# A change to a kernel

A Trainium2 kernel in Tile for eight cores. Each change is traced through the code before it is run; then its result is given, and at the end why.

## The inputs

From the reference program:

~~~python
D_MODEL = 2048
BATCH = 1
SEQ = 512
DEPTH = 1
CHUNK = 64
ATTN_WINDOW = 128
WINDOW_CHUNKS = ATTN_WINDOW // CHUNK
HEAD_DIM = 64
N_Q_HEADS = D_MODEL // (2 * HEAD_DIM)
N_KV_HEADS = 2
Q_PER_KV = N_Q_HEADS // N_KV_HEADS
ATTN_WIDTH = N_Q_HEADS * HEAD_DIM
KV_WIDTH = N_KV_HEADS * HEAD_DIM
POOL_WINDOWS = (2, 4, 8, 16)
POOL_WIDTH = D_MODEL // 2
N_POOL_GROUPS = len(POOL_WINDOWS)
POOL_GROUP = POOL_WIDTH // N_POOL_GROUPS
IN_WIDTH = ATTN_WIDTH + 2 * KV_WIDTH + POOL_WIDTH + 2 * D_MODEL
PEER_HEADS = 8
N_KEYS = 128
N_EXPERTS = N_KEYS * N_KEYS
PEER_QUERY_DIM = 256
PEER_HALF = PEER_QUERY_DIM // 2
PEER_TOPK = 16
PEER_TOKEN_BLOCK = 128
N_MOD = 6
RMS_EPS = 1e-6
kernel_name = "chunk_causal_hybrid_swa_pool_peer_block"
_drawn_inputs = setup_float32
def setup_float32(seed: int = 0) -> dict:
    key = jax.random.key(0)
    ks = jax.random.split(key, 20)
    f32 = jnp.float32
    L, D = DEPTH, D_MODEL
    def nrm(k, shape, scale):
        return jax.random.normal(k, shape, f32) * scale
    return {
        "x": nrm(ks[0], (BATCH, SEQ, D), 1.0),
        "c": nrm(ks[1], (BATCH, D), 1.0),
        "w_ada": nrm(ks[2], (L, D, N_MOD * D), 0.5 * D ** -0.5),
        "b_ada": nrm(ks[3], (L, N_MOD * D), 0.01),
        "norm1_g": 1.0 + nrm(ks[4], (L, D), 0.05),
        "w_in": nrm(ks[5], (L, D, IN_WIDTH), D ** -0.5),
        "q_norm_g": 1.0 + nrm(ks[6], (L, HEAD_DIM), 0.05),
        "k_norm_g": 1.0 + nrm(ks[7], (L, HEAD_DIM), 0.05),
        "attn_sinks": nrm(ks[8], (L, N_Q_HEADS), 1.0),
        "pool_group_w": nrm(ks[9], (L, N_POOL_GROUPS, POOL_GROUP, POOL_GROUP), POOL_GROUP ** -0.5),
        "pool_scale": 1.0 + nrm(ks[10], (L, POOL_WIDTH), 0.1),
        "w_branch_attn": nrm(ks[11], (L, ATTN_WIDTH, D), ATTN_WIDTH ** -0.5),
        "w_branch_pool": nrm(ks[12], (L, POOL_WIDTH, D), POOL_WIDTH ** -0.5),
        "w_out": nrm(ks[13], (L, D, D), D ** -0.5),
        "norm2_g": 1.0 + nrm(ks[14], (L, D), 0.05),
        "w_query": nrm(ks[15], (L, D, PEER_HEADS * PEER_QUERY_DIM), D ** -0.5),
        "sub_keys": nrm(ks[16], (L, PEER_HEADS, 2, N_KEYS, PEER_HALF), PEER_HALF ** -0.5),
        "expert_down": nrm(ks[17], (L, N_EXPERTS, D), D ** -0.5),
        "expert_up": nrm(ks[18], (L, N_EXPERTS, D), (PEER_HEADS * PEER_TOPK) ** -0.5),
    }
def setup_float32(seed=0):
    import zlib
    import numpy as np
    out = dict(_drawn_inputs(seed))
    spreads = {}
    factors = {'b_ada': 8.0,
     'norm1_g': 6.721,
     'q_norm_g': 8.0,
     'k_norm_g': 8.0,
     'attn_sinks': 8.0,
     'pool_scale': 3.853,
     'norm2_g': 8.0,
     'w_query': 3.842,
     'sub_keys': 3.865,
     'expert_down': 4.283,
     'expert_up': 3.845}
    for name, (base, spread) in spreads.items():
        noise = np.random.default_rng([zlib.crc32(name.encode()), seed]).standard_normal(out[name].shape)
        drawn = base * np.exp(spread * noise) if base else spread * noise
        out[name] = __import__('jax').numpy.asarray(drawn.astype(out[name].dtype))
    for name, factor in factors.items():
        out[name] = (out[name] * factor).astype(out[name].dtype)
    return out
def setup_inputs():
    return {k: jnp.asarray(v).astype(jnp.bfloat16) for k, v in setup_float32(0).items()}
~~~

## The kernel

This version passes the check below. Parts that the changes do not touch are left out, as marked.

~~~python
import numpy as np
from concourse import mybir
import concourse.bass as bass
AF = mybir.ActivationFunctionType
ALU = mybir.AluOpType
AX = mybir.AxisListType
bf = mybir.dt.bfloat16
f16 = mybir.dt.float16
f32 = mybir.dt.float32
u16 = mybir.dt.uint16
RG = [list(range(8))]
EPS = 1e-6
NWT = 18
NNAT = 4
NPE = 4
def input_shard_spec():
    c8 = ("core_a", "core_b", "hbm")
    return {
        "expert_down": (None, c8, None),
        "expert_up": (None, c8, None),
        "sub_keys": (None, c8, None, None, None),
        "attn_sinks": (None, c8),
# ... lines 23 to 28 left out
def core_table():
    tab = np.zeros((8, 128, 24), np.float32)
    for r in range(8):
        w = 2 ** (r // 2 + 1)
        for k in range(4):
            tab[r, :, k] = 1.0 if 2 ** k < w else 0.0
        tab[r, :, 4] = 1.0 / w
        for t in range(16):
            tab[r, :, 8 + t] = w / min(t + 1, w)
    return tab
def kernel(tc, ins, outs):
    nc = tc.nc
    V, A, G, T, S = nc.vector, nc.scalar, nc.gpsimd, nc.tensor, nc.sync
# ... lines 42 to 44 left out
    def pace(ins, ev):
        tc.add_manual_dep(ins.ins, ev.ins.name, mybir.DependencyInfo(mybir.DependencyClass.Sync, mybir.DependencyReason.DATA),
                          reason="pace")
    def exchange(out, inp, **pat):
        with tc.collective(replica_groups=RG, shared_outs=[out], sems=1) as cc:
            (recv,) = cc.sems
            inc = cc.remote_dma_broadcast_einops(out, inp, remote_sem=recv, **pat)
            m = mark()
            cc.wait_inc(recv, inc, acquire=[out])
        return m
    def mark():
        return G.memset(P0.tile([1, 1], f32, name="mark", tag="mark", bufs=24)[:], 0.0)
    def gather(out, inp, pat):
        return exchange(out, inp, repeat=pat)
    def a2a(out, inp, pat):
        return exchange(out, inp, rearrange=pat)
    ET = mybir.EngineType
    with tc.sbuf_pool(name="p0", bufs=1) as P0, tc.psum_pool(name="ps", bufs=2) as PS:
        def acc(name="acc"):
            return PS.tile([128, 512], f32, name=name, tag="acc", bufs=4)
        def tpp(dt=bf, n=1024):
            return PS.tile([128, n], dt, name="tp", tag="tp", bufs=2)
        def smp(name="smp", shape=(128, 512)):
            return PS.tile(list(shape), f32, name=name, tag="sm", bufs=2)
        def rsqrt(out, in_, scale=1.0):
            A.activation(out=out, in_=in_, func=AF.Sqrt, bias=epst[0:out.shape[0]], scale=scale)
            V.reciprocal(out, out)
        evac_n = [0]
        def evac(out, in_, act_only=False):
            evac_n[0] += 1
            if evac_n[0] % 2 and not act_only:
                V.tensor_copy(out, in_)
            else:
                A.copy(out, in_)
        def wt(name):
            return P0.tile([128, 8, 256], bf, name=name, tag="wt", bufs=NWT)
        def load(out, in_, ev=None):
            d = S.dma_start(out=out, in_=in_)
            if ev is not None:
                pace(d, ev)
        def wload(name, src, ev=None):
            ts = []
            for f in range(2):
                t = wt(name)
                load(t[:], src[:, 8 * f:8 * f + 8, :], ev)
                ts.append(t)
            return ts
        wada_src = ins["w_ada"][0].rearrange("(k p) c -> p k c", p=128)
        def ada_load(c, ev=None):
            return wload("ada", wada_src[:, :, bass.ds(pid * 256 + 2048 * c, 256)], ev)
        dsrc = ins["expert_down"][0].rearrange("(b p) d -> p b d", p=128)
        usrc = ins["expert_up"][0].rearrange("(b p) d -> p b d", p=128)
        nats, dT = [], []
        dquad = ins["expert_down"][0].rearrange("(b q j) (r a f) -> b a j r q f", q=4, j=32, a=4, f=64)
        def down_load(n, ev=None):
            for _ in range(n):
                i = len(nats)
                nat = P0.tile([128, 2048], bf, name="nat", tag="nat", bufs=NNAT)
                if i < NPE:
                    load(nat[:], dsrc[:, i, :], ev)
                else:
                    nv = nat[:].rearrange("p (r q f) -> p r q f", r=8, q=4)
                    for a in range(4):
                        load(nv[32 * a:32 * a + 32], dquad[i, a], ev)
                nats.append(nat)
        def down_block(act_only=False):
            i = len(dT)
            nat = nats[i]
            t = P0.tile([128, 2048], bf, name="dT", tag="wt", bufs=NWT)
            if i < NPE:
                for q in range(2):
                    tp = tpp()
                    for j in range(8):
                        k = 8 * q + j
                        T.transpose(tp[:, 128 * j:128 * j + 128], half(nat[:], k // 2, k % 2), identb[:])
                    evac(t[:, 1024 * q:1024 * q + 1024], tp[:], act_only)
                tv = t[:].rearrange("p (k e) -> p k e", k=16)
                dT.append([tv[:, k, :] for k in range(16)])
            else:
                V.transpose(t[:].bitcast(f32), nat[:].bitcast(f32))
                tv = t[:].rearrange("p (r e o) -> p r e o", r=8, o=2)
                dT.append([tv[:, k // 2, :, k % 2] for k in range(16)])
        def half(t, r, o):
            return t[:, 256 * r:256 * r + 256].rearrange("p (a o) -> p a o", o=2)[:, :, o]
        def hx(t, k):
            return t[:, k // 8, :, k % 8, :]
        identb = P0.tile([128, 128], bf, name="identb")
        identh = P0.tile([128, 128], f16, name="identh")
        ones1b = P0.tile([128, 1], bf, name="ones1b")
        iotaE = P0.tile([128, 128, 16], f16, name="iotaE")
        iota16 = P0.tile([128, 16], f16, name="iota16")
        x1T = P0.tile([128, 2, 512], f32, name="x1T")
        modv = P0.tile([128, 12], f32, name="modv")
        vecT = P0.tile([128, 64], f32, name="vecT")
        vecT2 = P0.tile([128, 32], f32, name="vecT2")
        sc2 = P0.tile([128, 16, 2], f16, name="sc2")
        dg2 = P0.tile([128, 2, 128], f16, name="dg2")
        epst = P0.tile([128, 1], f32, name="epst")
        dummy = P0.tile([1, 1], f32, name="dummy")
        skT = P0.tile([128, 2, 128], bf, name="skT")
        hT = P0.tile([128, 2, 8, 8, 64], f16, name="hT", tag="xT_h2g", bufs=1)
        def mod_chunk(c, t, vt):
            mp = smp("modp", (128, 2, 2))
            for h in range(2):
                for k in range(16):
                    T.matmul(mp[:, h, :], lhsT=(half(t[k // 8][:, k % 8, :], 0, h) if c > 1 else t[k // 8][:, k % 8, 128 * h:128 * h + 128]), rhs=sc2[:, k, :],
                             start=(k == 0), stop=(k == 15))
            tmp = P0.tile([128, 2], f32, name="modtmp", bufs=2)
            V.tensor_tensor(out=tmp[:], in0=mp[:, :, 0], in1=vt, op=ALU.add)
            V.tensor_tensor(out=modv[:, 2 * c:2 * c + 2], in0=mp[:, :, 1], in1=tmp[:], op=ALU.add)
        with tc.sbuf_pool(name="p1", bufs=1) as P1, \
                tc.manual_schedule(engines={ET.SP, ET.PE, ET.DVE, ET.Activation, ET.Pool}):
            def t2k(name, shape=(128, 512), dt=f32):
                return P1.tile(list(shape), dt, name=name, tag="t2k", bufs=7)
            win = ins["w_in"][0].rearrange("(k p) c -> p k c", p=128)
            xs = P1.tile([64, 2048], bf, name="xs", tag="xs_gat")
            vec = P1.tile([64, 128], bf, name="vec")
# ... lines 162 to 176 left out
            onesf = P1.tile([128, 128], f32, name="onesf")
            V.memset(onesf[:], 1.0)
            vec2 = P1.tile([8, 128], bf, name="vec2")
            bv2 = P1.tile([128, 5, 2], bf, name="bv2")
# ... lines 181 to 184 left out
            hsel = P1.tile([128, 128], f32, name="hsel")
# ... lines 186 to 188 left out
            identf = P1.tile([128, 128], f32, name="identf")
# ... lines 190 to 192 left out
            tabt = P1.tile([128, 24], f32, name="tabt")
            G.dma_start(out=tabt[:], in_=ctab[bass.ds(gpid, 1)].rearrange("a p k -> (a p) k"))
            sinkr = P1.tile([1, 2], bf, name="sinkr")
            G.dma_start(out=sinkr[:], in_=ins["attn_sinks"][:, :])
            qkg = P1.tile([2, 128], bf, name="qkg")
# ... lines 198 to 200 left out
            selT = P1.tile([128, 128], f32, name="selT")
# ... lines 202 to 204 left out
            pws = [P1.tile([128, 528], f32, name=f"pw{i}") for i in range(3)]
# ... lines 206 to 213 left out
            silu = P1.tile([128, 16], f32, name="silu")
            ssq = P1.tile([64, 1], f32, name="ssq")
            junk = t2k("junk", (64, 1024), bf)
            ssq2 = P1.tile([64, 2], f32, name="ssq2")
# ... lines 218 to 224 left out
            dgr = P1.tile([64, 64], f32, name="dgr")
# ... lines 226 to 228 left out
            rr = P1.tile([128, 64], f32, name="rr")
# ... lines 230 to 236 left out
            mg1 = P1.tile([128, 8, 4], f32, name="mg1")
# ... lines 238 to 241 left out
            hi = P1.tile([128, 16, 64], f16, name="hi", tag="hl_wbp")
            gs1 = P1.tile([128, 16], f32, name="gs1")
            V.scalar_tensor_tensor(out=gs1[:].rearrange("p (r h) -> p r h", h=2), in0=mg1[:, :, 2:4], scalar=1.0,
                                   in1=vecT[:, 16:32].rearrange("p (r h) -> p r h", h=2), op0=ALU.add, op1=ALU.mult)
            hi = P1.tile([128, 16, 64], f16, name="hi", tag="hl_wbp")
            wg = [[wt("wg"), wt("wg")] for u in range(2)]
            with tc.collective(replica_groups=RG, shared_outs=[hT[:, 0], hT[:, 1]], sems=2) as cc:
# ... lines 249 to 263 left out
                for f in range(2):
                    cc.wait_inc(cc.sems[f], incs[f], acquire=[hT[:, f]])
            for f in range(2):
                load(wqp[f][:, :, 128:256], win[:, 8 * f:8 * f + 8, bass.ds(pid * 128 + 1280, 128)], m_hi)
            for f in range(2):
                load(wg[0][f][:], win[:, 8 * f:8 * f + 8, bass.ds(pid * 256 + 2304, 256)], m_hi)
            hkv = P1.tile([128, 16, 2, 64], f16, name="hkv", tag="hkv_pg")
# ... lines 271 to 276 left out
            qkT = P1.tile([128, 2], f32, name="qkT")
            V.tensor_copy(qkT[:], qkp[:, 0:2])
            gqk = P1.tile([128, 1], f32, name="gqk")
            V.scalar_tensor_tensor(out=gqk[:], in0=qkT[:, 0:1], scalar=0.125, in1=qkT[:, 1:2], op0=ALU.mult, op1=ALU.mult)
            sink2 = P1.tile([1, 2], f32, name="sink2")
            V.tensor_copy(sink2[:], sinkr[:])
            sinkrow = P1.tile([1, 128], f32, name="sinkrow")
# ... lines 284 to 286 left out
            sink = P1.tile([128, 1], f32, name="sink")
# ... lines 288 to 292 left out
            zv = P1.tile([128, 128], f32, name="zv")
            zk2 = P1.tile([128, 2, 2, 64], f32, name="zk2")
# ... lines 295 to 299 left out
            kvs = P1.tile([128, 8, 96], f32, name="kvs", tag="kvs_pT")
            ksq = P1.tile([128, 2, 64], f32, name="ksq")
            A.activation(out=ksq[:], in_=kd[:], func=AF.Square)
            aq, ap_ = acc("aq"), acc("ap_")
            def mm_q(k0, k1):
                for k in range(k0, k1):
                    T.matmul(aq[:], lhsT=wqp[k // 8][:, k % 8, 0:128], rhs=hx(hT, k), start=(k == 0), stop=(k == 15))
            def mm_p(k0, k1):
                for k in range(k0, k1):
                    T.matmul(ap_[:], lhsT=wqp[k // 8][:, k % 8, 128:256], rhs=hx(hT, k), start=(k == 0), stop=(k == 15))
# ... lines 310 to 317 left out
            rk = P1.tile([128, 2, 64], f32, name="rk")
# ... lines 319 to 322 left out
            kvr = P1.tile([128, 8, 96], f32, name="kvr")
# ... lines 324 to 330 left out
            wbp = P1.tile([128, 8, 256], bf, name="wbp", tag="hl_wbp")
# ... lines 332 to 338 left out
            vw = P1.tile([128, 8, 64], f16, name="vw")
# ... lines 340 to 353 left out
            rq = P1.tile([128, 8], f32, name="rq")
# ... lines 355 to 364 left out
            mx = P1.tile([128, 8], f32, name="mx")
# ... lines 366 to 369 left out
            nmx = P1.tile([128, 8], f32, name="nmx")
            V.tensor_scalar(out=nmx[:], in0=mx[:], scalar1=sink[:], scalar2=-1.0, op0=ALU.max, op1=ALU.mult)
            A.activation(out=dummy[:], in_=epst[0:1, :], func=AF.Exp)
            pr = P1.tile([128, 8, 128], f16, name="pr")
            ls = P1.tile([128, 8], f32, name="ls")
            es = P1.tile([128, 8], f32, name="es")
# ... lines 376 to 382 left out
            def pool_step(k, cur):
                nxt = pws[1 + k % 2]
                st = 2 ** k
                V.scalar_tensor_tensor(out=nxt[:, 16:528], in0=cur[:, 16 - st:528 - st], scalar=tabt[:, k:k + 1],
                                       in1=cur[:, 16:528], op0=ALU.mult, op1=ALU.add)
                return nxt
# ... lines 389 to 392 left out
            yps2 = P1.tile([128, 2, 512], f16, name="yps2")
            ags = []
            def mm_gate(i, k0, k1):
                if k0 == 0:
                    ags.append(acc("ag"))
                for k in range(k0, k1):
                    T.matmul(ags[i][:], lhsT=wg[i // 2][k // 8][:, k % 8, 128 * (i % 2):128 * (i % 2) + 128], rhs=hx(hT, k),
                             start=(k == 0), stop=(k == 15))
            mm_gate(0, 0, 16)
            ptp = tpp(f16)
            pT = P1.tile([128, 8, 128], f16, name="pT", tag="kvs_pT")
# ... lines 404 to 409 left out
            pls = P1.tile([128, 512], f16, name="pls")
            V.scalar_tensor_tensor(out=pls[:], in0=cur[:, 16:528], scalar=tabt[:, 4:5], in1=pws[0][:, 16:528],
                                   op0=ALU.mult, op1=ALU.subtract)
            plr = P1.tile([128, 8, 64], f16, name="plr")
# ... lines 414 to 440 left out
            yp2 = P1.tile([128, 8, 2, 512], f16, name="yp2")
# ... lines 442 to 444 left out
            skn = P1.tile([128, 2, 128], bf, name="skn")
# ... lines 446 to 448 left out
            gat = P1.tile([128, 4, 512], f16, name="gat", tag="xs_gat")
# ... lines 450 to 455 left out
            xlT = P1.tile([128, 2, 512], bf, name="xlT")
# ... lines 457 to 464 left out
            mgg = P1.tile([128, 2, 8, 2, 256], f16, name="mgg")
            ssl = P1.tile([128, 2, 2], f32, name="ssl")
            ssg = P1.tile([128, 2, 8, 2], f32, name="ssg")
            h2s = t2k("h2s", (128, 2, 2, 256), f16)
            h2g = P0.tile([128, 2, 8, 2, 256], f16, name="h2g", tag="xT_h2g", bufs=1)
# ... lines 470 to 486 left out
            def project(t, hook=None):
                ao = acc("ao")
                for o in range(2):
                    for k in range(16):
                        T.matmul(ao[:, 256 * o:256 * o + 256], lhsT=half(wout[k // 8][:, k % 8, :], 0, o),
                                 rhs=mgg[:, t, k // 2, k % 2, :], start=(k == 0), stop=(k == 15))
                        if hook and o == 0 and k == 7:
                            hook()
                    ts = slice(256 * t, 256 * t + 256)
                    V.scalar_tensor_tensor(out=x1T[:, o, ts], in0=ao[:, 256 * o:256 * o + 256], scalar=modv[:, 4 + o:5 + o],
                                           in1=xlT[:, o, ts], op0=ALU.mult, op1=ALU.add)
                    A.activation(out=sq2[:, o, ts], in_=x1T[:, o, ts], func=AF.Square)
            def sums(t):
                ss2 = smp("ss2", (128, 2, 2))
                for o in range(2):
                    for b in range(2):
                        c = 256 * t + 128 * b
                        T.matmul(ss2[:, o, b:b + 1], lhsT=sq2[:, o, c:c + 128], rhs=ones1b[:], start=True, stop=True,
                                 skip_group_check=True)
                V.reduce_sum(ssl[:, t, :], ss2[:].rearrange("p o b -> p b o"), axis=AX.X)
            def norm2(t):
                sst = P1.tile([128, 2], f32, name="sst", bufs=2)
                V.reduce_sum(sst[:], ssg[:, t].rearrange("p r b -> p b r"), axis=AX.X)
                rsqrt(sst[:], sst[:], 1.0 / 2048)
                r2 = smp("r2", (128, 256))
                dgr2 = t2k("dgr2", (128, 2, 128))
                for b in range(2):
                    V.tensor_scalar(out=dgr2[:, b, :], in0=identf[:], scalar1=sst[:, b:b + 1], scalar2=None, op0=ALU.mult)
                    T.matmul(r2[:, 128 * b:128 * b + 128], lhsT=onesf[:], rhs=dgr2[:, b, :], start=True, stop=True)
                for o in range(2):
                    hu = t2k("hu", (128, 256))
                    V.scalar_tensor_tensor(out=hu[:], in0=x1T[:, o, 256 * t:256 * t + 256], scalar=gs2[:, o:o + 1], in1=r2[:],
                                           op0=ALU.mult, op1=ALU.mult)
                    A.activation(out=h2s[:, t, o, :], in_=hu[:], func=AF.Identity, bias=modv[:, 6 + o:7 + o])
            dests = [mgg[:, 0], mgg[:, 1], ssg[:, 0], ssg[:, 1], h2g[:, 0], h2g[:, 1]]
            srcs = [mgs[:, 0], mgs[:, 1], ssl[:, 0], ssl[:, 1], h2s[:, 0], h2s[:, 1]]
            with tc.collective(replica_groups=RG, shared_outs=dests, sems=6) as cc:
                incs = [0] * 6
                def send(i):
                    incs[i] = cc.remote_dma_broadcast_einops(dests[i], srcs[i], remote_sem=cc.sems[i],
                                                             repeat="R p f -> S p R f" if i in (2, 3) else "R p a f -> S p R a f")
                    return mark()
                def recv(i):
                    cc.wait_inc(cc.sems[i], incs[i], acquire=[dests[i]])
                branch(0)
                send(0)
# ... lines 533 to 542 left out
                gs2 = P1.tile([128, 2], f32, name="gs2")
# ... lines 544 to 551 left out
                project(1, lambda: sums(0))
                m_ss = send(2)
                recv(2)
                down_load(1, m_ss)
                sums(1)
                norm2(0)
# ... lines 558 to 566 left out
                down_block()
            down_load(16 - len(nats), m_h2)
            down_block()
        with tc.sbuf_pool(name="p2", bufs=1) as P2, \
                tc.manual_schedule(engines={ET.SP, ET.PE, ET.DVE, ET.Activation, ET.Pool}):
            x1hi = P2.tile([128, 2, 512], f16, name="x1hi")
            x1lo = P2.tile([128, 2, 512], f16, name="x1lo")
            G.tensor_copy(x1hi[:], x1T[:])
            G.tensor_tensor(out=x1lo[:], in0=x1T[:], in1=x1hi[:], op=ALU.subtract)
            pqh = P2.tile([128, 2, 512], f16, name="pqh")
            pql = P2.tile([128, 2, 512], f16, name="pql")
            ssb = P2.tile([128, 4, 2, 128], f32, name="ssb")
            def query(t):
                aq2 = acc("aq2")
                for h in range(2):
                    for k in range(16):
                        T.matmul(aq2[:, 256 * h:256 * h + 256], lhsT=wqry[k // 8][:, k % 8, 128 * h:128 * h + 128],
                                 rhs=h2g[:, t, k // 2, k % 2, :], start=(k == 0), stop=(k == 15))
                av = aq2[:].rearrange("p (h t) -> p h t", h=2)
                ts = slice(256 * t, 256 * t + 256)
                A.copy(pqh[:, :, ts], av)
                V.tensor_tensor(out=pql[:, :, ts], in0=av, in1=pqh[:, :, ts], op=ALU.subtract)
            def scores(t):
                sp2 = smp("sp2", (128, 4, 128))
                for j in range(4):
                    b, h = 2 * t + j // 2, j % 2
                    T.matmul(sp2[:, j, :], lhsT=pqh[:, h, 128 * b:128 * b + 128], rhs=skT[:, h, :], start=True, stop=False)
                    T.matmul(sp2[:, j, :], lhsT=pql[:, h, 128 * b:128 * b + 128], rhs=skT[:, h, :], start=False, stop=True)
                A.copy(ssb[:, 2 * t:2 * t + 2, :, :].rearrange("p b h k -> p (b h k)"), sp2[:].rearrange("p a k -> p (a k)"))
            query(0)
            query(1)
            scores(0)
            act = P2.tile([128, 16, 512], bf, name="act")
            ups = []
            def expert_in(n, hooks={}):
                for _ in range(n):
                    i = len(ups)
                    if len(dT) < min(i + 2, 16):
                        down_block(True)
                    aa = acc("aa")
                    for k in range(16):
                        T.matmul(aa[:], lhsT=dT[i][k], rhs=h2g[:, :, k // 2, k % 2, :], start=(k == 0), stop=(k == 15))
                        if k in hooks:
                            hooks[k]()
                    A.activation(out=act[:, i, :], in_=aa[:], func=AF.Gelu)
                    if i == 2:
                        adas[5] = ada_load(5)
                    u = P0.tile([128, 2048], bf, name="up", tag="wt", bufs=NWT)
                    load(u[:], usrc[:, i, :])
                    ups.append(u)
# ... lines 617 to 620 left out
            sv = P2.tile([128, 4, 2, 16], f32, name="sv")
            si = P2.tile([128, 4, 2, 16], u16, name="si")
            top = P2.tile([128, 4, 16], f32, name="top")
            pos = P2.tile([128, 4, 16], u16, name="pos")
            def top16(vals, out_v, out_i, n):
                tmp = P2.tile([128, n], f32, name=f"tk{n}")
                V.max(out_v[:, 0:8], vals)
                V.match_replace(out=tmp[:], in_to_replace=out_v[:, 0:8], in_values=vals, imm_value=-3.0e38)
                V.max(out_v[:, 8:16], tmp[:])
                V.max_index(out_i[:, 0:8], out_v[:, 0:8], vals)
                V.max_index(out_i[:, 8:16], out_v[:, 8:16], tmp[:])
            for b in range(4):
                for h in range(2):
                    top16(ssb[:, b, h, :], sv[:, b, h, :], si[:, b, h, :], 128)
                cand = P2.tile([128, 16, 16], f32, name="cand", bufs=2)
                G.tensor_tensor(out=cand[:], in0=sv[:, b, 0, :].unsqueeze(2).to_broadcast([128, 16, 16]),
                                in1=sv[:, b, 1, :].unsqueeze(1).to_broadcast([128, 16, 16]), op=ALU.add)
                top16(cand[:].rearrange("p a b -> p (a b)"), top[:, b, :], pos[:, b, :], 256)
                down_block()
            gt = P2.tile([128, 4, 16], f32, name="gt")
            V.tensor_tensor(out=gt[:], in0=top[:], in1=top[:, :, 0:1].to_broadcast([128, 4, 16]), op=ALU.subtract)
            A.activation(out=gt[:], in_=gt[:], func=AF.Exp)
            gsum = P2.tile([128, 4], f32, name="gsum")
            V.reduce_sum(gsum[:], gt[:], axis=AX.X)
            V.reciprocal(gsum[:], gsum[:])
            pk = P2.tile([128, 4, 3, 16], f16, name="pk")
            V.tensor_tensor(out=pk[:, :, 2, :], in0=gt[:], in1=gsum[:].unsqueeze(2).to_broadcast([128, 4, 16]), op=ALU.mult)
            sif = P2.tile([128, 4, 2, 16], f16, name="sif")
            V.tensor_copy(sif[:], si[:])
            pab = P2.tile([128, 2, 64], u16, name="pab")
            pabf = P2.tile([128, 2, 64], f16, name="pabf")
# ... lines 652 to 655 left out
            for ab, eng in ((0, V), (1, G)):
                oh = P2.tile([128, 64, 16], f16, name=f"oh{ab}")
# ... lines 658 to 662 left out
                ohr = P2.tile([128, 64], f32, name=f"ohr{ab}")
                V.reduce_sum(ohr[:], oh[:], axis=AX.X)
                V.tensor_copy(pk[:, :, ab, :], ohr[:].rearrange("p (b k) -> p b k", b=4))
            expert_in(5)
            down_block()
            pks = P2.tile([64, 4, 2, 48], f16, name="pks")
            for u in range(2):
                V.tensor_copy(pks[:, :, u, :], pk[64 * u:64 * u + 64, :, :, :].rearrange("p b c k -> p b (c k)"))
            pkr = P2.tile([64, 8, 48], f16, name="pkr")
            a2a(pkr[:], pks[:].rearrange("p b u f -> p (b u) f"), "R p S f -> S p R f")
            pkc = P2.tile([64, 3, 8, 16], f16, name="pkc")
            V.tensor_copy(pkc[:], pkr[:].rearrange("p r (c k) -> p c r k", c=3))
            ijp = tpp(f16)
            for c in range(3):
                T.transpose(ijp[:, 64 * c:64 * c + 64], pkc[:, c, :, :].rearrange("p r k -> p (r k)"), identh[0:64, 0:64])
            ijg = P2.tile([128, 3, 64], f16, name="ijg")
            V.tensor_copy(ijg[:].rearrange("p c t -> p (c t)"), ijp[:, 0:192])
            expert_in(1)
            gsend = P2.tile([128, 8, 16, 64], f16, name="gsend", tag="gs16")
            gv = gsend[:].rearrange("p s i t -> p (s i) t")
            for bt in range(4):
                oi = P2.tile([128, 128, 16], f16, name="oi", tag="oi", bufs=2)
                oj = P2.tile([128, 128, 16], f16, name="oj", tag="oj", bufs=2)
                idx = [ijg[:, c, 16 * bt:16 * bt + 16].unsqueeze(1).to_broadcast([128, 128, 16]) for c in range(3)]
                V.tensor_tensor(out=oj[:], in0=iotaE[:], in1=idx[1], op=ALU.is_equal)
                V.tensor_tensor(out=oi[:], in0=iotaE[:], in1=idx[0], op=ALU.is_equal)
                V.tensor_tensor(out=oj[:], in0=oj[:], in1=idx[2], op=ALU.mult)
                if len(dT) < 16:
                    down_block()
                def gates4(q):
                    gp = smp("gp", (128, 4, 128))
                    for t in range(4):
                        T.matmul(gp[:, t, :], lhsT=oj[:, :, 4 * q + t], rhs=oi[:, :, 4 * q + t], start=True, stop=True)
                    t0 = 16 * bt + 4 * q
                    A.copy(gv[:, :, t0:t0 + 4].rearrange("p i t -> p t i"), gp[:])
                expert_in(1, {3 + 4 * q: (lambda q=q: gates4(q)) for q in range(4)})
            grecv = P2.tile([128, 8, 16, 64], f16, name="grecv", tag="gr16")
            a2a(grecv[:].rearrange("p r i t -> p r (i t)"), gsend[:].rearrange("p s i t -> p s (i t)"), "R p S f -> S p R f")
            def apply_gates(i0, i1):
                for i in range(i0, i1):
                    av = act[:, i, :].rearrange("p (r a) -> p r a", r=8)
                    V.tensor_tensor(out=av, in0=av, in1=grecv[:, :, i, :], op=ALU.mult)
            mod_chunk(5, adas[5], vecT2[:, 14:16])
            for h in range(2):
                V.tensor_scalar(out=dg2[:, h, :], in0=identb[:], scalar1=modv[:, 10 + h:11 + h], scalar2=None, op0=ALU.mult)
            n0 = len(ups)
            for i in range(n0, 16):
                expert_in(1)
            apply_gates(0, 16)
            pieces = ((0, 256), (256, 128), (384, 64), (448, 64))
            state = []
            def up_send(pc, hook):
                t0, W = pieces[pc]
                ysend = P2.tile([128, 8, 2, W], bf, name=f"ysend{pc}", tag="gs16" if pc == 0 else "oi", bufs=1 if pc == 0 else 2)
                yrecv = P2.tile([128, 8, 2, W], bf, name=f"yrecv{pc}", tag="gr16" if pc == 0 else "oj", bufs=1 if pc == 0 else 2)
                for s in range(8):
                    yp = acc("yp")
                    for h in range(2):
                        for i in range(16):
                            T.matmul(yp[:, W * h:W * h + W], lhsT=half(ups[i][:], s, h), rhs=act[:, i, t0:t0 + W],
                                     start=(i == 0), stop=(i == 15))
                    evac(ysend[:, s, :, :].rearrange("p h t -> p (h t)"), yp[:, 0:2 * W])
                    if s == 5 and hook:
                        hook()
                a2a(yrecv[:].rearrange("p r h t -> p r (h t)"), ysend[:].rearrange("p s h t -> p s (h t)"), "R p S f -> S p R f")
                state.append(yrecv)
            def finish_piece(pc):
                t0, W = pieces[pc]
                yrecv = state[pc]
                nb, pw = max(W // 128, 1), min(W, 128)
                osend = P2.tile([pw, nb, 256], bf, name=f"osend{pc}")
                for b in range(nb):
                    tt = t0 + 128 * b
                    fp = smp("fp")
                    for h in range(2):
                        o = half(fp[0:pw, 0:256], 0, h)
                        T.matmul(o, lhsT=x1hi[:, h, tt:tt + pw], rhs=identh[:], start=True, stop=False)
                        T.matmul(o, lhsT=x1lo[:, h, tt:tt + pw], rhs=identh[:], start=False, stop=False)
                        for r in range(8):
                            T.matmul(o, lhsT=yrecv[:, r, h, 128 * b:128 * b + pw], rhs=dg2[:, h, :], start=False, stop=(r == 7))
                    evac(osend[:, b, :], fp[0:pw, 0:256])
                for b in range(nb):
                    og = P0.tile([pw, 8, 256], bf, name="og", tag="nat", bufs=NNAT)
                    gather(og[:], osend[:, b, :], "R p c -> S p R c")
                    S.dma_start(out=outs[0][0, t0 + 128 * b:t0 + 128 * b + pw, :], in_=og[:].rearrange("p r c -> p (r c)"))
            for pc in range(4):
                up_send(pc, (lambda: finish_piece(pc - 1)) if pc else None)
            finish_piece(3)
~~~

## The check

Each version is built for the chip and then run in the instruction-level simulator with its race detector on. The run must end, and the outputs must be finite and agree with the reference within bounds. A version can fail by a data race, a semaphore race, a deadlock, NaN or inf, wrong values, a read of memory that it has not written, or a refusal by the build. The simulator fills memory that was never written with NaN and refuses most reads of bytes that still belong to an earlier tile. Tile gives a tile its slot at its first write; tiles of one tag take their slots in the order in which the code first writes them, while other ready work may be reordered; a deadlock over slots is found when the kernel is built.

## Change 1, to the kernel above

~~~diff
--- before.py
+++ after.py
@@ -484,14 +484,14 @@
                 V.tensor_tensor(out=t2[:], in0=bp[:].rearrange("p (m t) -> p m t", m=2), in1=gat[:, 2:4, ts], op=ALU.mult)
                 V.tensor_tensor(out=t1[:], in0=ba[:].rearrange("p (m t) -> p m t", m=2), in1=gat[:, 0:2, ts], op=ALU.mult)
                 V.tensor_tensor(out=mgs[:, t], in0=t1[:], in1=t2[:], op=ALU.add)
-            def project(t, hook=None):
+            def project(t, hooks={}):
                 ao = acc("ao")
                 for o in range(2):
                     for k in range(16):
                         T.matmul(ao[:, 256 * o:256 * o + 256], lhsT=half(wout[k // 8][:, k % 8, :], 0, o),
                                  rhs=mgg[:, t, k // 2, k % 2, :], start=(k == 0), stop=(k == 15))
-                        if hook and o == 0 and k == 7:
-                            hook()
+                        if (o, k) in hooks:
+                            hooks[o, k]()
                     ts = slice(256 * t, 256 * t + 256)
                     V.scalar_tensor_tensor(out=x1T[:, o, ts], in0=ao[:, 256 * o:256 * o + 256], scalar=modv[:, 4 + o:5 + o],
                                            in1=xlT[:, o, ts], op0=ALU.mult, op1=ALU.add)
@@ -549,12 +549,11 @@
                 down_block()
                 A.activation(out=dummy[:], in_=epst[0:1, :], func=AF.Sqrt)
                 project(0)
-                project(1, lambda: sums(0))
+                project(1, {(0, 7): lambda: sums(0), (1, 13): lambda: norm2(0)})
                 m_ss = send(2)
                 recv(2)
                 down_load(1, m_ss)
                 sums(1)
-                norm2(0)
                 send(3)
                 m_h0 = send(4)
                 recv(3)
@@ -564,15 +563,17 @@
                 m_h2 = send(5)
                 recv(4)
                 recv(5)
-                down_block()
             down_load(16 - len(nats), m_h2)
-            down_block()
         with tc.sbuf_pool(name="p2", bufs=1) as P2, \
                 tc.manual_schedule(engines={ET.SP, ET.PE, ET.DVE, ET.Activation, ET.Pool}):
-            x1hi = P2.tile([128, 2, 512], f16, name="x1hi")
-            x1lo = P2.tile([128, 2, 512], f16, name="x1lo")
-            G.tensor_copy(x1hi[:], x1T[:])
-            G.tensor_tensor(out=x1lo[:], in0=x1T[:], in1=x1hi[:], op=ALU.subtract)
+            x1hi = P2.tile([128, 2, 64], f16, name="x1hi")
+            x1lo = P2.tile([128, 2, 64], f16, name="x1lo")
+            x1v = x1T[:].rearrange("p h (r a) -> p h r a", r=8)
+            for h in range(2):
+                x1l = x1v[:, h, :, 56:64]
+                G.tensor_copy(x1hi[:, h].rearrange("p (r a) -> p r a", r=8), x1l)
+                G.tensor_tensor(out=x1lo[:, h].rearrange("p (r a) -> p r a", r=8), in0=x1l,
+                                in1=x1hi[:, h].rearrange("p (r a) -> p r a", r=8), op=ALU.subtract)
             pqh = P2.tile([128, 2, 512], f16, name="pqh")
             pql = P2.tile([128, 2, 512], f16, name="pql")
             ssb = P2.tile([128, 4, 2, 128], f32, name="ssb")
@@ -594,6 +595,7 @@
                     T.matmul(sp2[:, j, :], lhsT=pql[:, h, 128 * b:128 * b + 128], rhs=skT[:, h, :], start=False, stop=True)
                 A.copy(ssb[:, 2 * t:2 * t + 2, :, :].rearrange("p b h k -> p (b h k)"), sp2[:].rearrange("p a k -> p (a k)"))
             query(0)
+            down_block()
             query(1)
             scores(0)
             act = P2.tile([128, 16, 512], bf, name="act")
@@ -629,14 +631,18 @@
                 V.max(out_v[:, 8:16], tmp[:])
                 V.max_index(out_i[:, 0:8], out_v[:, 0:8], vals)
                 V.max_index(out_i[:, 8:16], out_v[:, 8:16], tmp[:])
-            for b in range(4):
-                for h in range(2):
-                    top16(ssb[:, b, h, :], sv[:, b, h, :], si[:, b, h, :], 128)
-                cand = P2.tile([128, 16, 16], f32, name="cand", bufs=2)
-                G.tensor_tensor(out=cand[:], in0=sv[:, b, 0, :].unsqueeze(2).to_broadcast([128, 16, 16]),
-                                in1=sv[:, b, 1, :].unsqueeze(1).to_broadcast([128, 16, 16]), op=ALU.add)
-                top16(cand[:].rearrange("p a b -> p (a b)"), top[:, b, :], pos[:, b, :], 256)
-                down_block()
+            cands = []
+            for b in range(5):
+                if b < 4:
+                    for h in range(2):
+                        top16(ssb[:, b, h, :], sv[:, b, h, :], si[:, b, h, :], 128)
+                    cand = P2.tile([128, 16, 16], f32, name="cand", bufs=2)
+                    G.tensor_tensor(out=cand[:], in0=sv[:, b, 0, :].unsqueeze(2).to_broadcast([128, 16, 16]),
+                                    in1=sv[:, b, 1, :].unsqueeze(1).to_broadcast([128, 16, 16]), op=ALU.add)
+                    cands.append(cand)
+                if b:
+                    top16(cands[b - 1][:].rearrange("p a b -> p (a b)"), top[:, b - 1, :], pos[:, b - 1, :], 256)
+                    down_block()
             gt = P2.tile([128, 4, 16], f32, name="gt")
             V.tensor_tensor(out=gt[:], in0=top[:], in1=top[:, :, 0:1].to_broadcast([128, 4, 16]), op=ALU.subtract)
             A.activation(out=gt[:], in_=gt[:], func=AF.Exp)
@@ -663,7 +669,7 @@
                 ohr = P2.tile([128, 64], f32, name=f"ohr{ab}")
                 V.reduce_sum(ohr[:], oh[:], axis=AX.X)
                 V.tensor_copy(pk[:, :, ab, :], ohr[:].rearrange("p (b k) -> p b k", b=4))
-            expert_in(5)
+            expert_in(6)
             down_block()
             pks = P2.tile([64, 4, 2, 48], f16, name="pks")
             for u in range(2):
@@ -672,79 +678,142 @@
             a2a(pkr[:], pks[:].rearrange("p b u f -> p (b u) f"), "R p S f -> S p R f")
             pkc = P2.tile([64, 3, 8, 16], f16, name="pkc")
             V.tensor_copy(pkc[:], pkr[:].rearrange("p r (c k) -> p c r k", c=3))
-            ijp = tpp(f16)
-            for c in range(3):
-                T.transpose(ijp[:, 64 * c:64 * c + 64], pkc[:, c, :, :].rearrange("p r k -> p (r k)"), identh[0:64, 0:64])
             ijg = P2.tile([128, 3, 64], f16, name="ijg")
-            V.tensor_copy(ijg[:].rearrange("p c t -> p (c t)"), ijp[:, 0:192])
-            expert_in(1)
-            gsend = P2.tile([128, 8, 16, 64], f16, name="gsend", tag="gs16")
-            gv = gsend[:].rearrange("p s i t -> p (s i) t")
-            for bt in range(4):
-                oi = P2.tile([128, 128, 16], f16, name="oi", tag="oi", bufs=2)
-                oj = P2.tile([128, 128, 16], f16, name="oj", tag="oj", bufs=2)
-                idx = [ijg[:, c, 16 * bt:16 * bt + 16].unsqueeze(1).to_broadcast([128, 128, 16]) for c in range(3)]
-                V.tensor_tensor(out=oj[:], in0=iotaE[:], in1=idx[1], op=ALU.is_equal)
-                V.tensor_tensor(out=oi[:], in0=iotaE[:], in1=idx[0], op=ALU.is_equal)
-                V.tensor_tensor(out=oj[:], in0=oj[:], in1=idx[2], op=ALU.mult)
-                if len(dT) < 16:
-                    down_block()
-                def gates4(q):
-                    gp = smp("gp", (128, 4, 128))
-                    for t in range(4):
-                        T.matmul(gp[:, t, :], lhsT=oj[:, :, 4 * q + t], rhs=oi[:, :, 4 * q + t], start=True, stop=True)
-                    t0 = 16 * bt + 4 * q
-                    A.copy(gv[:, :, t0:t0 + 4].rearrange("p i t -> p t i"), gp[:])
-                expert_in(1, {3 + 4 * q: (lambda q=q: gates4(q)) for q in range(4)})
-            grecv = P2.tile([128, 8, 16, 64], f16, name="grecv", tag="gr16")
-            a2a(grecv[:].rearrange("p r i t -> p r (i t)"), gsend[:].rearrange("p s i t -> p s (i t)"), "R p S f -> S p R f")
-            def apply_gates(i0, i1):
+            def token_columns():
+                ijp = tpp(f16)
+                for c in range(3):
+                    T.transpose(ijp[:, 64 * c:64 * c + 64], pkc[:, c, :, :].rearrange("p r k -> p (r k)"), identh[0:64, 0:64])
+                V.tensor_copy(ijg[:].rearrange("p c t -> p (c t)"), ijp[:, 0:192])
+            expert_in(1, {9: token_columns})
+            gsend = P2.tile([128, 4, 8, 16, 16], f16, name="gsend", tag="gs16")
+            grecv = P2.tile([128, 4, 8, 16, 16], f16, name="grecv", tag="gr16")
+            def apply_gates(bt, i0, i1):
                 for i in range(i0, i1):
-                    av = act[:, i, :].rearrange("p (r a) -> p r a", r=8)
-                    V.tensor_tensor(out=av, in0=av, in1=grecv[:, :, i, :], op=ALU.mult)
-            mod_chunk(5, adas[5], vecT2[:, 14:16])
-            for h in range(2):
-                V.tensor_scalar(out=dg2[:, h, :], in0=identb[:], scalar1=modv[:, 10 + h:11 + h], scalar2=None, op0=ALU.mult)
-            n0 = len(ups)
-            for i in range(n0, 16):
-                expert_in(1)
-            apply_gates(0, 16)
-            pieces = ((0, 256), (256, 128), (384, 64), (448, 64))
-            state = []
-            def up_send(pc, hook):
-                t0, W = pieces[pc]
-                ysend = P2.tile([128, 8, 2, W], bf, name=f"ysend{pc}", tag="gs16" if pc == 0 else "oi", bufs=1 if pc == 0 else 2)
-                yrecv = P2.tile([128, 8, 2, W], bf, name=f"yrecv{pc}", tag="gr16" if pc == 0 else "oj", bufs=1 if pc == 0 else 2)
-                for s in range(8):
-                    yp = acc("yp")
+                    av = act[:, i, :].rearrange("p (r b a) -> p r b a", r=8, b=4)[:, :, bt, :]
+                    V.tensor_tensor(out=av, in0=av, in1=grecv[:, bt, :, i, :], op=ALU.mult)
+            with tc.collective(replica_groups=RG, shared_outs=[grecv[:, bt] for bt in range(4)], sems=4) as cc:
+                incs = [0] * 4
+                def gsend_to(bt):
+                    incs[bt] = cc.remote_dma_broadcast_einops(
+                        grecv[:, bt].rearrange("p r i t -> p r (i t)"), gsend[:, bt].rearrange("p s i t -> p s (i t)"),
+                        remote_sem=cc.sems[bt], rearrange="R p S f -> S p R f")
+                def grecv_of(bt):
+                    cc.wait_inc(cc.sems[bt], incs[bt], acquire=[grecv[:, bt]])
+                for bt in range(4):
+                    oi = P2.tile([128, 128, 16], f16, name="oi", tag="oi", bufs=2)
+                    oj = P2.tile([128, 128, 16], f16, name="oj", tag="oj", bufs=2)
+                    idx = [ijg[:, c, 16 * bt:16 * bt + 16].unsqueeze(1).to_broadcast([128, 128, 16]) for c in range(3)]
+                    V.tensor_tensor(out=oj[:], in0=iotaE[:], in1=idx[1], op=ALU.is_equal)
+                    V.tensor_tensor(out=oi[:], in0=iotaE[:], in1=idx[0], op=ALU.is_equal)
+                    V.tensor_tensor(out=oj[:], in0=oj[:], in1=idx[2], op=ALU.mult)
+                    if len(dT) < 16:
+                        down_block()
+                    gv = gsend[:, bt].rearrange("p s i t -> p (s i) t")
+                    def gates4(q):
+                        gp = smp("gp", (128, 4, 128))
+                        for t in range(4):
+                            T.matmul(gp[:, t, :], lhsT=oj[:, :, 4 * q + t], rhs=oi[:, :, 4 * q + t], start=True, stop=True)
+                        A.copy(gv[:, :, 4 * q:4 * q + 4].rearrange("p i t -> p t i"), gp[:])
+                    expert_in(1, {3 + 4 * q: (lambda q=q: gates4(q)) for q in range(4)})
+                    gsend_to(bt)
+                    if bt:
+                        grecv_of(bt - 1)
+                grecv_of(3)
+                mod_chunk(5, adas[5], vecT2[:, 14:16])
+                for h in range(2):
+                    V.tensor_scalar(out=dg2[:, h, :], in0=identb[:], scalar1=modv[:, 10 + h:11 + h], scalar2=None, op0=ALU.mult)
+                n = len(ups)
+                apply_gates(0, 0, n)
+                while len(ups) < 16:
+                    expert_in(1)
+                for bt in range(4):
+                    apply_gates(bt, n if bt == 0 else 0, 16)
+            pieces = ((0, 16), (16, 16), (32, 16), (48, 8), (56, 8))
+            ysends, yrecvs, ogs, osends, accs = [], [], [], [], []
+            for pc, (a0, na) in enumerate(pieces):
+                W = 8 * na
+                ysends.append(P2.tile([128, 8, 2, W], bf, name=f"ysend{pc}", tag="ysend", bufs=2))
+                if pc < 4:
+                    yrecvs.append(P2.tile([128, 8, 2, W], bf, name=f"yrecv{pc}", tag="oi" if pc < 2 else "oj", bufs=2))
+                else:
+                    yrecvs.append(P2.tile([128, 8, 2, W], bf, name=f"yrecv{pc}"))
+                ogs.append(P0.tile([W, 8, 256], bf, name="og", tag="nat" if pc else "og0", bufs=NNAT if pc else 1))
+                osends.append(P2.tile([W, 256], bf, name=f"osend{pc}"))
+                accs.append(P2.tile([128, 2, W], bf, name=f"xo{pc}"))
+            outv = outs[0][0].rearrange("(r a) d -> r a d", r=8)
+            dests = [y[:].rearrange("p r h t -> p r (h t)") for y in yrecvs] + [o[:] for o in ogs]
+            with tc.collective(replica_groups=RG, shared_outs=dests, sems=10) as cc:
+                incs = [0] * 10
+                def recv(i):
+                    cc.wait_inc(cc.sems[i], incs[i], acquire=[dests[i]])
+                def up(pc, hooks={}):
+                    a0, na = pieces[pc]
+                    W = 8 * na
+                    for s in range(8):
+                        yp = acc("yp")
+                        for h in range(2):
+                            for i in range(16):
+                                T.matmul(yp[:, W * h:W * h + W], lhsT=half(ups[i][:], s, h),
+                                         rhs=act[:, i, :].rearrange("p (r a) -> p r a", r=8)[:, :, a0:a0 + na],
+                                         start=(i == 0), stop=(i == 15))
+                        A.copy(ysends[pc][:, s, :, :].rearrange("p h t -> p (h t)"), yp[:, 0:2 * W])
+                        if s in hooks:
+                            hooks[s]()
+                    incs[pc] = cc.remote_dma_broadcast_einops(
+                        dests[pc], ysends[pc][:].rearrange("p s h t -> p s (h t)"), remote_sem=cc.sems[pc],
+                        rearrange="R p S f -> S p R f")
+                def reduce(pc):
+                    a0, na = pieces[pc]
+                    W = 8 * na
+                    y = yrecvs[pc]
+                    ys = P2.tile([128, 2, W], f32, name="ys", bufs=2)
+                    V.tensor_tensor(out=ys[:], in0=y[:, 0], in1=y[:, 1], op=ALU.add)
+                    for r in range(2, 8):
+                        V.tensor_tensor(out=ys[:], in0=ys[:], in1=y[:, r], op=ALU.add)
                     for h in range(2):
-                        for i in range(16):
-                            T.matmul(yp[:, W * h:W * h + W], lhsT=half(ups[i][:], s, h), rhs=act[:, i, t0:t0 + W],
-                                     start=(i == 0), stop=(i == 15))
-                    evac(ysend[:, s, :, :].rearrange("p h t -> p (h t)"), yp[:, 0:2 * W])
-                    if s == 5 and hook:
-                        hook()
-                a2a(yrecv[:].rearrange("p r h t -> p r (h t)"), ysend[:].rearrange("p s h t -> p s (h t)"), "R p S f -> S p R f")
-                state.append(yrecv)
-            def finish_piece(pc):
-                t0, W = pieces[pc]
-                yrecv = state[pc]
-                nb, pw = max(W // 128, 1), min(W, 128)
-                osend = P2.tile([pw, nb, 256], bf, name=f"osend{pc}")
-                for b in range(nb):
-                    tt = t0 + 128 * b
-                    fp = smp("fp")
-                    for h in range(2):
-                        o = half(fp[0:pw, 0:256], 0, h)
-                        T.matmul(o, lhsT=x1hi[:, h, tt:tt + pw], rhs=identh[:], start=True, stop=False)
-                        T.matmul(o, lhsT=x1lo[:, h, tt:tt + pw], rhs=identh[:], start=False, stop=False)
-                        for r in range(8):
-                            T.matmul(o, lhsT=yrecv[:, r, h, 128 * b:128 * b + pw], rhs=dg2[:, h, :], start=False, stop=(r == 7))
-                    evac(osend[:, b, :], fp[0:pw, 0:256])
-                for b in range(nb):
-                    og = P0.tile([pw, 8, 256], bf, name="og", tag="nat", bufs=NNAT)
-                    gather(og[:], osend[:, b, :], "R p c -> S p R c")
-                    S.dma_start(out=outs[0][0, t0 + 128 * b:t0 + 128 * b + pw, :], in_=og[:].rearrange("p r c -> p (r c)"))
-            for pc in range(4):
-                up_send(pc, (lambda: finish_piece(pc - 1)) if pc else None)
-            finish_piece(3)
+                        V.scalar_tensor_tensor(out=accs[pc][:, h].rearrange("p (r a) -> p r a", r=8),
+                                               in0=ys[:, h].rearrange("p (r a) -> p r a", r=8), scalar=modv[:, 10 + h:11 + h],
+                                               in1=x1v[:, h, :, a0:a0 + na], op0=ALU.mult, op1=ALU.add)
+                def emit(pc):
+                    a0, na = pieces[pc]
+                    W = 8 * na
+                    if pc < 4:
+                        fp = tpp()
+                        for h in range(2):
+                            T.transpose(fp[0:W, 128 * h:128 * h + 128], accs[pc][:, h, :], identb[:])
+                    else:
+                        fp = smp("fp")
+                        for h in range(2):
+                            o = fp[0:W, 128 * h:128 * h + 128]
+                            T.matmul(o, lhsT=x1hi[:, h, :], rhs=identh[:], start=True, stop=False)
+                            T.matmul(o, lhsT=x1lo[:, h, :], rhs=identh[:], start=False, stop=False)
+                            for r in range(8):
+                                T.matmul(o, lhsT=yrecvs[pc][:, r, h, :], rhs=dg2[:, h, :], start=False, stop=(r == 7))
+                    V.tensor_copy(osends[pc][:].rearrange("p (a o) -> p o a", o=2), fp[0:W, 0:256].rearrange("p (o a) -> p o a", o=2))
+                    incs[5 + pc] = cc.remote_dma_broadcast_einops(ogs[pc][:], osends[pc][:], remote_sem=cc.sems[5 + pc],
+                                                                  repeat="R p c -> S p R c")
+                def store(pc):
+                    a0, na = pieces[pc]
+                    recv(5 + pc)
+                    for r in range(8):
+                        S.dma_start(out=outv[r, a0:a0 + na, :], in_=ogs[pc][na * r:na * r + na].rearrange("p r c -> p (r c)"))
+                up(0)
+                recv(0)
+                reduce(0)
+                up(1, {5: lambda: emit(0)})
+                store(0)
+                recv(1)
+                reduce(1)
+                up(2, {5: lambda: emit(1)})
+                store(1)
+                recv(2)
+                reduce(2)
+                up(3, {6: lambda: emit(2)})
+                store(2)
+                recv(3)
+                reduce(3)
+                up(4, {6: lambda: emit(3)})
+                store(3)
+                recv(4)
+                emit(4)
+                store(4)
~~~

### Trace

1. The hunks in order.
 - `project`: `hook` becomes a dict keyed `(o, k)`.
 - Calls: `norm2(0)` moves from after `recv(2)` into `project(1)` at (1, 13). It touches `ssg`, `sst`, the `sm` tag and `t2k`.
 - `down_block` calls move later; one now sits between the two queries.
 - `x1hi`/`x1lo` shrink to 64 columns, taken from `x1v[..., 56:64]`.
 - `top16` over `cand` is delayed by one trip (tag `cand`, bufs 2).
 - `expert_in(6)`; the `ijp` transposes move into a hook at k = 9.
 - Gates: `gsend`/`grecv` are cut in four, with one collective of 4 semaphores.
 - Tail: five pieces, one collective of 10 semaphores; tags `ysend`, `oi`, `oj`, `nat`, `og0`; `reduce` on the Vector engine, `emit` by transposes or matmuls.

2. `project` hooks. `project(0)` has an empty dict. In `project(1)`, (0, 7) calls `sums(0)` and (1, 13) calls `norm2(0)`. `sums(0)` needs `sq2[:, o, 0:256]`, written at the end of each `o` in `project(0)`, so its input exists. It writes `ssl[:, 0, :]`, this core's share of the squares. The hook's matmuls go to the `sm` bank and the open group to the `acc` bank, so `first_mm` there does not clear the open group's bits; the Trainium skill's PSUM page limits that clearing to one bank.

3. Does `norm2(0)` find its input at (1, 13)? Its first read is `V.reduce_sum(sst[:], ssg[:, t].rearrange("p r b -> p b r"), axis=AX.X)` with t = 0, over 8 ranks by 2 blocks. `ssg` is `P1.tile([128, 2, 8, 2], f32, name="ssg")`. In the printed code its only writer is the exchange, where `dests[2]` is `ssg[:, 0]` and `srcs[2]` is `ssl[:, 0]`. That exchange starts at `m_ss = send(2)` and is acquired at `recv(2)`.

4. Order after the change: `project(1, {...})` runs to its end, `norm2(0)` included, and only then come `m_ss = send(2)` and `recv(2)`. Before the change, `norm2(0)` followed `sums(1)`, itself after `recv(2)`. The wait in `recv(2)` (`cc.wait_inc(cc.sems[2], incs[2], acquire=[dests[2]])`) therefore no longer precedes the read.

5. Could an earlier `send(2)` stand in an omitted line? The printed sequence holds the only `send(2)` the diff shows, and its source exists only after `sums(0)`, called inside `project(1)` itself. Between (0, 7) and (1, 13) the loop issues only matmuls, one `scalar_tensor_tensor` and one `Square`. Nothing there can fill `ssg[:, 0]`. On the first and only trip, this core's own part is not sent when the read is traced, and the Vector queue is in program order under `manual_schedule`. A peer's part could at best arrive unordered with the read, since each peer's own `send(2)` also follows its `norm2(0)`. The read thus meets bytes no one has written under that name: 16 floats per partition, filled with NaN by the simulator or refused.

6. Consequence: `sst` goes through `rsqrt`, then `dgr2`, `r2`, `hu` and `h2s[:, 0]`, which `send(4)` distributes. The damage would reach every token of the first half, if the run went past the read.

7. Space. The outer pool adds `og0`, 8·256·2 = 4096 bytes. The `p2` pool adds `ysend` 2·4096, `yrecv4` 2048, `xo` 3·512 + 2·256 = 2048 and `ys` 2·1024, and loses 2·1792 on `x1hi`/`x1lo`, a net 10752. The outer pool's visible larger tiles are `wt` 73728, `nat` 16384, `hT` 16384, `iotaE` 4096 and `x1T` 4096, with about 2.5 KB of small ones. The visible `p2` tiles before were about 94 KB, mostly `act` 16384, gates 32768, `oi`/`oj` 16384, scores and queries about 12 KB. The sum rises from about 211,000 to about 226,000 bytes. The Trainium skill's SBUF page gives 224 KiB (229,376) active and about 208 KiB (212,992) after the descriptor scratch. Whether the builder refuses depends on whether it holds back that scratch and how it packs slots, so this remains an open rival rather than a settled refusal.

8. `cand` delay. At b = 2 the third tile needs a slot of two; the tile of b = 0 was last read at b = 1, where `cands[0]` was ranked. At b = 4 only `cands[3]` is read. The rotation closes.

9. Gates. `gsend[:, bt]` is 8·16·16 per partition, and `grecv` is indexed `[:, bt, :, i, :]`, 8 by 16, matching `av` with r = 8, b = 4, a = 16. Semaphore `bt` is used once and waited once. `grecv_of(0..2)` come in trips 1 to 3, `grecv_of(3)` after. `apply_gates(0, 0, n)` and the later ranges cover each (bt, i) once.

10. Tail slots. `ysend` 2 has the slot of `ysend` 0, whose send is acquired by `recv(0)` only for receipt; the slot release waits on the send as an accessor. `yrecv` 0 and 1 fill both `oi` slots and 2 and 3 both `oj` slots at 4096 bytes, equal to 128·16·2. `og` 1 to 4 fill the four `nat` slots. None is reused afterwards.

11. Tail values. `x1hi` columns are (r, a) for a in 56:64, which is piece 4 exactly, (56, 8). For earlier pieces `reduce` forms y·modv + x1 per half and `emit` transposes it. The output copy restores the column interleave (o, a) to (a, o). In `emit(4)` the two groups share a bank but run one after the other. `tpp()` is bf16, as are `accs` and `identb`. These agree.

12. Ranking. The certain fault is the read of `ssg[:, 0]` by `norm2(0)` ahead of `send(2)` and `recv(2)`. The space total could bring a build refusal earlier, but rests on an unconfirmed limit. An unordered remote write against that read is the same fault seen later, and NaN would be its downstream sign. The forecast is a read of memory that was never written.

Verdict before the run: it reads memory that it has not written, or goes out of bounds (chance of passing: 3 in 100).

### Result

The version was refused by the build.

~~~text
ValueError: Not enough space for pool "p2" with 102.15625 kb per partition, max_allocated=0 in MemoryType.SB. There was 88.90625 kb per partition left
Pool allocated at kernel.py:634
~~~

## Trying a fix

Pool "p2" asks for 102.15625 kb per partition where 88.90625 kb is left, so 13.25 kb, or 13,568 bytes, is missing. The change brings two `ysend` slots of 4096 bytes and a `yrecv` of 2048 for piece 4 into `p2`, and `og0`, 4096 bytes, into the outer pool, beside `xo` and `ys`, while slots stand idle in the tail. Once `apply_gates` is done, `gs16` and `gr16` are free. Of the 18 `wt` slots 16 hold `ups` and two are free. Moving those tiles there gives back 14,336 bytes and keeps every piece. Behind this lies the fault of trace steps 3 to 5: `norm2(0)` reads `ssg[:, 0]` before `send(2)` and `recv(2)`. The exchange has to move into the (0, 7) hook so that the (1, 13) hook stays.

~~~diff
--- before.py
+++ after.py
@@ -550,7 +550,11 @@
                 A.activation(out=dummy[:], in_=epst[0:1, :], func=AF.Sqrt)
                 project(0)
-                project(1, {(0, 7): lambda: sums(0), (1, 13): lambda: norm2(0)})
-                m_ss = send(2)
-                recv(2)
+                sent = []
+                def share0():
+                    sums(0)
+                    sent.append(send(2))
+                    recv(2)
+                project(1, {(0, 7): share0, (1, 13): lambda: norm2(0)})
+                m_ss = sent[0]
                 down_load(1, m_ss)
                 sums(1)
@@ -733,10 +737,10 @@
             for pc, (a0, na) in enumerate(pieces):
                 W = 8 * na
-                ysends.append(P2.tile([128, 8, 2, W], bf, name=f"ysend{pc}", tag="ysend", bufs=2))
+                ysends.append(P0.tile([128, 8, 2, W], bf, name=f"ysend{pc}", tag="wt", bufs=NWT))
                 if pc < 4:
                     yrecvs.append(P2.tile([128, 8, 2, W], bf, name=f"yrecv{pc}", tag="oi" if pc < 2 else "oj", bufs=2))
                 else:
-                    yrecvs.append(P2.tile([128, 8, 2, W], bf, name=f"yrecv{pc}"))
-                ogs.append(P0.tile([W, 8, 256], bf, name="og", tag="nat" if pc else "og0", bufs=NNAT if pc else 1))
+                    yrecvs.append(P2.tile([128, 8, 2, W], bf, name=f"yrecv{pc}", tag="gr16"))
+                ogs.append((P0 if pc else P2).tile([W, 8, 256], bf, name="og", tag="nat" if pc else "gs16", bufs=NNAT if pc else 1))
                 osends.append(P2.tile([W, 256], bf, name=f"osend{pc}"))
                 accs.append(P2.tile([128, 2, W], bf, name=f"xo{pc}"))
~~~

Pool "p2" falls to 92.15625 kb and the room for it rises to 92.90625 kb, so 0.75 kb stays free. `ssg[:, 0]` is now sent and acquired before `norm2(0)` reads it. New risks are a `wt` tile in a left-out line that lives into the tail, the handover of the gate buffers to tiles that peers write, and the earlier `t2k` writes of `norm2(0)`. The large unrun tail may also hide a race. A pass is likelier than not. Chance of passing: 71 in 100.

The patched version passed the check.

The patched version was built and run without a fault in the check, though not on a chip. The patch cures the shortage of space and the early read, and keeps all five pieces and both hooks. It gives up separate storage: `og0` now waits for the sends out of `gsend`, and `yrecv4` for the last read of `grecv`. That exactly two `wt` slots are free rests partly on left-out lines. The pass shows that the tiles fit, and tests no hunk alone.

## Why change 1 failed

The deciding rule is that a pool must fit in what the outer pool leaves, out of the roughly 208 KiB that the Trainium skill's SBUF page gives as usable. Before the change `p2` needed 93,856 bytes of 95,136, so 1,280 were spare and the growth of 14,848 could not fit. For `ssg[:, 0]` the rule is that `recv(2)` orders only this core's accesses that come after it in the code. Before the change it stood above `norm2(0)`.

On a chip. The build refuses this version, so no program exists and nothing reaches a chip.

The trace in hindsight. Step 7 had nearly the right numbers (the small printed outer tiles come to 3,008 bytes, not about 2.5 KB) but left them undecided. It wrote that refusal "depends on whether it holds back that scratch", although the SBUF page it cites gives about 208 KiB usable.

The total could be formed to within 160 bytes. The printed outer tiles, marks included and each slot rounded up to 32 bytes, come to 121,792 with `og0`. Adding 104,608 gives 226,400 against 212,992, an excess of 13,408. The true shortfall is 160 bytes more. Step 12 then put a runtime fault above a build refusal, although a build that fails runs nothing.

Steps 3 to 5 name a second fault, and it holds on the printed code. How it would show was not run. The patched version lacks it: `share0` issues `send(2)` and `recv(2)` at (0, 7).

Step 10 is loosely worded on `recv(0)`: it acquires only `dests[0]`, the receive buffer, and no send. Step 10 also gives all four `yrecv` tiles 4096 bytes, but `yrecv` 3 is 2,048 and half fills its slot.

To carry over. When a change adds pool tiles or tags, add up the pools that are open together, each tag once at its largest tile times `bufs`, against the roughly 208 KiB usable on trn2. Tiles in left-out lines can only raise that sum. Settle that sum before ranking any fault that needs a run.
